# A change to a kernel

A Trainium2 kernel in raw Bass. Each change is traced through the code before it is run; then its result is given, and at the end why.

## The inputs

From the reference program:

~~~python
D_MODEL = 1024
BATCH = 1
SEQ = 512
DEPTH = 2
EPS = 1e-6
DA_HEADS = 8
DA_QK_DIM = 64
DA_V_DIM = 2 * DA_QK_DIM
DA_WIDTH = DA_HEADS * DA_V_DIM
Q_BLOCK = 128
ML_HEADS = 4
ML_QK_DIM = 128
ML_V_DIM = 256
ML_WIDTH = ML_HEADS * ML_V_DIM
ML_CHUNK = 128
CONV_WIDTH = 4
SG_GROUPS = 8
SG_CHUNK = 128
SG_WIDTH = 2 * D_MODEL
SG_GROUP_DIM = SG_WIDTH // SG_GROUPS
EVEN_SIZES = (
    DA_HEADS * 2 * DA_QK_DIM,
    DA_HEADS * 2 * DA_QK_DIM,
    DA_WIDTH,
    DA_WIDTH,
    2 * ML_HEADS * ML_QK_DIM,
    ML_WIDTH,
    ML_HEADS,
    ML_HEADS,
    ML_WIDTH,
    ML_WIDTH,
)
EVEN_IN = sum(EVEN_SIZES)
ODD_SIZES = (SG_WIDTH, SG_WIDTH, SG_WIDTH)
ODD_IN = sum(ODD_SIZES)
DEPTH_2 = 1
N_META = 16
CONV_WIDTH_2 = 3
D_CONV = D_MODEL
CONV_GROUPS = 16
SB_HEAD_DIM = 64
SB_HEADS = 16
D_ATTN = SB_HEADS * SB_HEAD_DIM
N_BRANCH = 2
D_IN = 3 * D_CONV + 3 * D_ATTN + N_BRANCH * D_MODEL
D_FF = 2816
RMS_EPS = 1e-6
_drawn_inputs = setup_inputs
def setup_inputs(seed=0):
    out = dict(first_inputs(seed))
    for name, value in second_inputs(seed + 1).items():
        if name != "x":
            out[name + "_2"] = value
    return out
def setup_inputs(seed=0):
    import zlib
    import numpy as np
    out = dict(_drawn_inputs(seed))
    spreads = {}
    factors = {'l0_b_igate': 64.0,
     'l0_conv_b': 3.16,
     'l0_lambda_q2': 5.565,
     'l0_lambda_k2': 27.493,
     'b_gate_2': 8.0,
     'l0_lambda_q1': 64.0,
     'l0_lambda_k1': 64.0}
    for name, (base, spread) in spreads.items():
        noise = np.random.default_rng([zlib.crc32(name.encode()), seed]).standard_normal(out[name].shape)
        drawn = base * np.exp(spread * noise) if base else spread * noise
        out[name] = __import__('jax').numpy.asarray(drawn.astype(out[name].dtype))
    for name, factor in factors.items():
        out[name] = (out[name] * factor).astype(out[name].dtype)
    return out
~~~

## The kernel

This version passes the check below. Parts that the changes do not touch are left out, as marked.

~~~python
import math
from contextlib import ExitStack
import concourse.bass as bass
from concourse import mybir
ALU = mybir.AluOpType
ACT = mybir.ActivationFunctionType
F32 = mybir.dt.float32
F32R = mybir.dt.float32r
BF16 = mybir.dt.bfloat16
AX_X = mybir.AxisListType.X
P = 128
EPS = 1e-6
# ... lines 13 to 30 left out
        self.start, self.per = self.base + self.n, per
# ... lines 32 to 41 left out
):
    _, T, D = x.shape
    KD = D // P
    NT = T // P
    NM = meta_tokens_2.shape[0]
    TF = NM + T
# ... lines 48 to 50 left out
    QD = l0_lambda_q1.shape[0]
    HD = D // (2 * QD)
    HM = l0_b_igate.shape[0]
    KW = l0_conv_w.shape[0]
    KF = w_down_2.shape[1] // P
# ... lines 56 to 62 left out
    O_0 = M_0 + 8 * HM
    V_0 = O_0 + 2 * KD
    U_0 = V_0 + 2 * KD
    R_0 = U_0 + 4 * KD
# ... lines 67 to 94 left out
    with ExitStack() as ctx:
        def sem(name):
            return ctx.enter_context(nc.semaphore(name))
        def sems(stage, names):
            return {n: sem(f"{stage}_{n}") for n in names.split()}
# ... lines 100 to 147 left out
        X = region(2 * KD * TF * 4)
        x_hi = sb(X, "x_hi", [P, KD, TF], F32R)
        x_lo = sb(X, "x_lo", [P, KD, TF], F32R)
        A = region(2 * KD * TA * 4)
        B = region(2 * KD * TA * 4)
# ... lines 153 to 166 left out
        y_hi = sb(again(A), "y_hi", [P, 2 * KD, T], F32R)
        y_lo = sb(again(B), "y_lo", [P, 2 * KD, T], F32R)
        ybuf = sb(again(X), "ybuf", [P, KD, TF])
# ... lines 170 to 189 left out
        zs = sb(w_, "zs", [P, 2, T])
# ... lines 191 to 223 left out
        s_lo = sb(again(A), "s_lo", [P, 2 * KD, T], F32R)
        s_hi = sb(again(B), "s_hi", [P, 2 * KD, T], F32R)
# ... lines 226 to 283 left out
        def bank(name, n=1):
            return ctx.enter_context(nc.psum_tensor(name, [P, n, 512], F32))
        pj = bank("pj", 2)
# ... lines 287 to 290 left out
        rb = bank("rb")
        banks = [pj[:, 0, :], pj[:, 1, :], zz[:, 0, :], zz[:, 1, :], tt[:, 0, :], oo[:, 0, :], aux[:, 0, :], rb[:, 0, :]]
        x_in = [sem(f"x_in{t}") for t in range(NT)]
        raw_in = [sem(f"raw_in{s}") for s in range(NSLOT)]
        hi_done = sem("hi_done")
        lo_done = sem("lo_done")
        tile_done = sem("tile_done")
# ... lines 298 to 304 stand in the diff
        ML = sems("mlstm", "conv_in conv silu_t qk v vturned vtok kturned ktok rows spread dmask enm products weights "
                           "update state den num tanh_o h square sums mean power diag spread_r tanh_z zs y yhi "
                           "ylo")
        SV = sems("spatial", "loaded masked turned half gelu sums mean power")
        SU = sems("gating", "gelu tanh z scaled mixed y yhi ylo")
        MX = sems("mix", "half q k v b c x g conv vturned vtok z log w a turned probsT pv o ychi yclo pc "
                         "meta_step ahi alo pa mhi mlo meta")
# ... lines 312 to 314 left out
        FF = sems("ffn", "half u conv gelu y yhi ylo sum turned copied")
# ... lines 316 to 327 left out
        def added(q):
            return (KD + 1) * ADDED.index(q)
        DOWN_ORDER = [KD - 2, KD - 1] + list(range(KD - 2))
        def weight_tile(w, c, r0=0):
            return w[r0:r0 + KD * P, bass.ds(c, P)].rearrange("(k p) n -> p k n", p=P)
        def column(name, k=0):
            r, at = col[name]
            return cols[r][:, bass.ds(at + k, 1)]
        block = ctx.enter_context(nc.Block())
        @block.sync
        def _(sp):
            for t in range(NT):
                sp.dma_start(xt[:, t, :], x[0, t * P:(t + 1) * P, :]).then_inc(x_in[t], 16)
            def fetch(n, it, per, src):
                slot, _ = weight_slot(n, it, per)
                sp.wait_ge(lo_done, n + per * it + 1)
                sp.dma_start(raw[:, slot], src).then_inc(raw_in[slot], 16)
            fetch(G_0, 0, 0, weight_tile(l0_w_in, MG))
            with sp.Fori(0, HD) as i:
# ... lines 347 to 353 left out
            with sp.Fori(0, KD // 2) as i:
                for b in range(4):
                    fetch(O_0 + b, i, 4, weight_tile(l0_w_out, i * (2 * P) + (b // 2) * P, (b % 2) * D))
# ... lines 357 to 359 left out
            with sp.Fori(0, KD) as i:
                for b in range(4):
                    fetch(U_0 + b, i, 4, weight_tile(l1_w_in, i * (2 * P) + ((b // 2) * P + (b % 2) * 4 * D)))
            with sp.Fori(0, KD // 2) as i:
                for b in range(4):
                    fetch(R_0 + b, i, 4, weight_tile(l1_w_out, i * (2 * P) + (b // 2) * P, (b % 2) * D))
# ... lines 366 to 383 left out
            for k in range(KD):
                sp.wait_ge(FF["copied"], k + 1)
# ... lines 386 to 389 left out
        def _(pool):
# ... lines 391 to 410 left out
            def power(mean, done, n, meta=0):
                pool.wait_ge(mean, n)
# ... lines 413 to 422 left out
            pool.wait_ge(ML["ylo"], 2 * HM)
            pool.wait_ge(N["summed"], 2)
# ... lines 425 to 434 left out
        def _(act):
            link = Chain(act, act_chain)
            def split(n, it=0, per=0):
                slot, turn = weight_slot(n, it, per)
                act.wait_ge(raw_in[slot], 16 * turn + 16)
                act.wait_ge(tile_done, n + per * it + 1)
                act.activation(w_hi[:, slot], raw[:, slot], ACT.Copy).then_inc(hi_done, 1)
            def finished(n, it=0, per=0):
                act.wait_ge(tile_done, n + per * it + NSLOT + 1)
            def squares(q, c0, c1, ready):
                for k in range(KD):
                    act.wait_ge(*ready(k))
                    if k >= 2:
                        if q in DIRECT:
                            act.wait_ge(N["columns"], KD * DIRECT.index(q) + k - 1)
                        else:
                            act.wait_ge(N["added"], added(q) + k)
                    act.activation(sq[:, k % 2, c0:c1], h[:, k, c0:c1], ACT.Square).then_inc(N["squared"], 1)
            def spread(q, meta=0, scale=1.0):
                act.wait_ge(N["spread"], q + 1)
                if meta:
                    act.activation(rbs[:, NM - meta:NM], aux[:, 0, 16:16 + meta], ACT.Copy, scale=scale)
                act.activation(rbs[:, NM:TF], rb[:, 0, :], ACT.Copy, scale=scale).then_inc(N["copied"], 1)
            def round_x(r, c0, c1):
                for k in range(KD):
                    act.wait_ge(N["scaled"], KD * r + k + 1)
                    act.activation(x_hi[:, k, c0:c1], xn[:, k % 2, c0:c1], ACT.Copy).then_inc(N["rounded"], 1)
# ... lines 462 to 477 left out
            act.activation(gate[:], pj[0:2 * HM, 0, :], ACT.Copy).then_inc(G["copied"], 1)
            act.wait_ge(G["copied"], 1)
# ... lines 480 to 502 left out
            def head(hd, par, proj=True, prev=True, prev2=True):
                for b in range(4):
# ... lines 505 to 513 left out
                    if b == 3 and prev2:
                        act.wait_ge(DA["y"], hd - 1)
                        act.activation(y_hi[:, bass.ds(hd - 2, 1), :], ysb[:].unsqueeze(1), ACT.Copy).then_inc(DA["yhi"], 1)
# ... lines 517 to 519 left out
                    if b < 2:
# ... lines 521 to 523 left out
                        act.activation((qT, kT)[b][:, par, :], pj[:, bk, :], ACT.Copy).then_inc(DA["qk"], 1)
                    elif b == 2:
# ... lines 526 to 528 left out
                        act.activation(vT[:], pj[:, bk, :], ACT.Copy).then_inc(DA["v"], 1)
                    else:
                        if prev:
                            act.wait_ge(DA["zs"], hd)
# ... lines 533 to 538 left out
            with act.Fori(0, HD // 2 - 1) as i:
                head(i * 2 + 2, 0)
                head(i * 2 + 3, 1)
            head(HD, 0, proj=False)
            head(HD + 1, 1, proj=False, prev=False)
            def ml_tail(hd):
                for v in range(2):
                    act.wait_ge(ML["y"], hd * 2 + (v + 1))
                    act.activation(y_hi[:, bass.ds(hd * 2 + (KD + v), 1), :], m_y[:, v:v + 1, :],
                                   ACT.Copy).then_inc(ML["yhi"], 1)
            def ml_head(hd, tail=True):
# ... lines 550 to 554 left out
                if tail:
                    act.wait_ge(ML["h"], hd * 2)
                finished(M_0, hd, 8)
                act.activation(m_cvin[:, 0, KW - 1:KW - 1 + T], bk(0), ACT.Copy).then_inc(ML["conv_in"], 1)
                if tail:
                    ml_tail(hd - 1)
                begin(1)
                finished(M_0 + 1, hd, 8)
                act.activation(m_cvin[:, 1, KW - 1:KW - 1 + T], bk(1), ACT.Copy).then_inc(ML["conv_in"], 1)
                act.wait_ge(ML["conv"], hd * 2 + 1)
                act.activation(m_tcv[:, 0, :], m_cvo[:, 0, :], ACT.Tanh, scale=0.5).then_inc(ML["silu_t"], 1)
                begin(2)
                act.wait_ge(ML["conv"], hd * 2 + 2)
                act.activation(m_tcv[:, 1, :], m_cvo[:, 1, :], ACT.Tanh, scale=0.5).then_inc(ML["silu_t"], 1)
                if tail:
                    act.wait_ge(ML["ylo"], hd * 2)
                finished(M_0 + 2, hd, 8)
                act.activation(m_vT[:, 0, :], bk(2), ACT.Copy).then_inc(ML["v"], 1)
                begin(3)
                act.wait_ge(ML["spread"], hd * 3 + 3)
                for c in range(NT):
                    ch = slice(c * P, (c + 1) * P)
                    ins = act.activation(m_kd[:, 1, c, :], zz[:, 0, ch], ACT.Exp,
                                         bias=acol[:, c, bass.ds(hd, 1)])
# ... lines 579 to 581 left out
                act.activation(m_vT[:, 1, :], bk(3), ACT.Copy).then_inc(ML["v"], 1)
# ... lines 583 to 593 left out
                act.wait_ge(ML["zs"], hd * 2 + 1)
                finished(M_0 + 7, hd, 8)
                act.activation(m_tr[:, 0, :], bk(7), ACT.Tanh, scale=0.5).then_inc(ML["tanh_z"], 1)
            ml_head(0, tail=False)
            with act.Fori(1, HM) as i:
                ml_head(i)
            ml_tail(HM - 1)
            def project(tile0, q, rounds):
                with act.Fori(0, rounds) as i:
                    for f in range(2):
# ... lines 604 to 612 stand in the diff
            spread(2)
            round_x(1, NM, TF)
            def v_unit(c, i):
                split(V_0 + c + AHEAD, i, 4)
                for b in range(2):
                    if b == 0:
                        act.wait_ge(SV["half"], i * 2 + (c // 2 + 1))
                    else:
                        finished(V_0 + c + 1, i, 4)
                    act.activation(gv[:, bass.ds(i * 4 + c, 2), 2 * b:2 * b + 2, :].rearrange("p f t n -> p t f n"),
                                   pj[:, b, :].rearrange("p (t f n) -> p t f n", t=2, f=2),
                                   ACT.Gelu_apprx_tanh).then_inc(SV["gelu"], 1)
# ... lines 625 to 628 left out
            def round_y(f):
                act.wait_ge(SU["y"], f + 1)
                act.activation(s_hi[:, bass.ds(f, 1), :], yb[:].unsqueeze(1), ACT.Copy).then_inc(SU["yhi"], 1)
            def uz(f, i, c, prev=True):
                split(U_0 + c + AHEAD, i, 4)
                if prev:
                    round_y(f - 1)
                finished(U_0 + c, i, 4)
                act.activation(ub[:], pj[:, (U_0 + c) % 2, :], ACT.Gelu_apprx_tanh).then_inc(SU["gelu"], 1)
                split(U_0 + c + 1 + AHEAD, i, 4)
                finished(U_0 + c + 1, i, 4)
                act.activation(zt[:], pj[:, (U_0 + c + 1) % 2, :], ACT.Tanh, scale=0.5).then_inc(SU["tanh"], 1)
# ... lines 641 to 646 left out
            project(R_0, 3, KD // 2)
            spread(3)
            squares(4, 0, TF, lambda k: (N["residual"], KD + k + 1))
            spread(4, NM)
# ... lines 651 to 665 left out
            def take(t, p, par, hf, first):
                if t == 0:
                    if not first and hf == 0:
                        act.wait_ge(MX["z"], (p - 1) * 8)
                    ins, done = act.activation(s_q[:, par, HALF[hf]], pj[:, hf, 0:HN], ACT.Copy, scale=QD ** -0.5), "q"
                elif t == 1:
                    ins, done = act.activation(s_k[:, par, FULL[hf]], pj[:, hf, 0:FN], ACT.Copy), "k"
                elif t == 2:
                    if hf == 0:
                        need(act, MX["vturned"], p)
                    ins, done = act.activation(s_v[:, FULL[hf]], pj[:, hf, 0:FN], ACT.Copy), "v"
                elif t == 3:
                    if hf == 0:
                        need(act, MX["conv"], p)
# ... lines 680 to 688 left out
            def round_o(k):
# ... lines 690 to 692 left out
                act.activation(a_hi[:, k, :], oT[:, k, :], ACT.Copy).then_inc(MX["ahi"], 1)
# ... lines 694 to 732 left out
            for k in range(KD):
                act.wait_ge(MX["conv"], NP)
                act.activation(c_hi[:, k, :], yc[:, k, :], ACT.Copy).then_inc(MX["ychi"], 1)
# ... lines 736 to 739 left out
            for f in range(KD):
# ... lines 741 to 744 left out
                act.activation(m_hi[:, f, :], gates[:, 1, f, :], ACT.Copy).then_inc(MX["mhi"], 1)
            for f in range(KD):
                split(W_0 + f + AHEAD)
                for hf in range(2):
# ... lines 749 to 753 left out
                    act.activation(ybufm[:, f, sl], pj[:, hf, 0:HN], ACT.Copy)
                    if f >= 2 and hf == 0:
                        act.wait_ge(N["added"], added(5) + f)
                    ins = act.activation(sq[:, f % 2, sl], pj[:, hf, 0:HN], ACT.Square)
                    ins.then_inc(N["squared"] if hf else MX["meta"], 1)
            spread(5, MA, 0.5)
            squares(6, A0, TF, lambda k: (N["residual"], 2 * KD + k + 1))
            spread(6, MA)
            round_x(3, A0, TF)
            def up(f, i, c, first=False):
                par = c // 2
                split(F_0 + c + AHEAD, i, 4)
                if not first:
                    act.wait_ge(FF["conv"], f - 1)
                for hf in range(2):
# ... lines 769 to 772 left out
                    act.activation(f_u[:, par, HALF[hf]], pj[:, hf, 0:HN], ACT.Copy).then_inc(FF["u"], 1)
                split(F_0 + c + 1 + AHEAD, i, 4)
                act.wait_ge(FF["conv"], f + 1)
                act.activation(f_g[:, par, :], f_c[:, par, :], ACT.Gelu_apprx_tanh).then_inc(FF["gelu"], 1)
            up(0, 0, 0, first=True)
            up(1, 0, 2, first=True)
# ... lines 779 to 781 left out
            def round_f(k, c):
# ... lines 783 to 785 left out
                act.activation(f_hi[:, c % 2, :], yf[:, bass.ds(k, 1), :].rearrange("p a t -> p (a t)"),
                               ACT.Copy).then_inc(FF["yhi"], 1)
# ... lines 788 to 799 left out
            for j, m in enumerate(DOWN_ORDER):
                act.wait_ge(FF["sum"], j + 1)
                if j >= 2:
                    act.wait_ge(N["added"], added(7) + j)
                act.activation(sq[:, j % 2, NM:TF], banks[m], ACT.Square).then_inc(N["squared"], 1)
            spread(7)
            for k in range(KD):
                act.wait_ge(FF["turned"], k + 1)
                act.activation(ob[:, :, k * P:(k + 1) * P], pj[:, k % 2, :].rearrange("p (t n) -> p t n", t=NT),
                               ACT.Copy).then_inc(FF["copied"], 1)
# ... lines 810 to 821 stand in the diff
                ins.then_inc(tile_done, 1)
            def xh(k):
                return x_hi[:, k, NM:TF]
            def xl(k):
                return x_lo[:, k, NM:TF]
            pe.wait_ge(S["consts"], 1)
            for t in range(NT):
# ... lines 829 to 833 left out
            pe.wait_ge(S["copied"], 1)
# ... lines 835 to 840 left out
            pe.wait_ge(S["copied"], KD)
# ... lines 842 to 844 left out
            def norm_sums(q, meta=0):
                pe.wait_ge(N["added"], added(q) + KD + 1)
# ... lines 847 to 852 left out
                ins.then_inc(N["summed"], 1)
            def block_sums(q, meta=0):
                for k in range(KD):
                    pe.wait_ge(N["squared"], KD * q + k + 1)
# ... lines 857 to 863 left out
                    ins.then_inc(N["columns"], 1)
                pe.wait_ge(N["columns"], KD * (DIRECT.index(q) + 1))
            def norm_spread(q, meta=0):
                pe.wait_ge(N["diag"], q + 1)
                if meta:
                    pe.matmul(aux[:, 0, 16:16 + meta], ones[0:meta, :], dg[0:meta, NT, 0:meta], start=True, stop=True)
                pe.matmul(rb[:, 0, :], ones[:], dg[:, 0:NT, :], start=True, stop=True).then_inc(N["spread"], 1)
# ... lines 871 to 874 left out
            def abreast(ready, products):
                pe.wait_ge(lo_done, products[-1][0] + NSLOT + 1)
                for k in range(KD):
                    ready(k)
                    for n, dst, hi, lo, tok, done in products:
                        slot, _ = weight_slot(n, 0, 0)
                        pe.matmul(dst, w_hi[:, slot, k, :], hi[:, k, tok], start=(k == 0), stop=False)
                        pe.matmul(dst, w_hi[:, slot, k, :], lo[:, k, tok], start=False, stop=False)
                        ins = pe.matmul(dst, w_lo[:, slot, k, :], hi[:, k, tok], start=False, stop=(k == KD - 1))
                        if k == KD - 1:
                            ins.then_inc(done, 1)
            pe.wait_ge(S["copied"], KD + 2)
# ... lines 887 to 899 left out
            def scores(hd, qt, par):
                j, n = hd * NT + qt, (qt + 1) * P
                if qt == 0:
                    pe.wait_ge(DA["qk"], hd * 2 + 2)
# ... lines 904 to 929 left out
            def head(hd, par, proj=True, prev=True, prev2=True):
                for b in range(4):
                    n = D_0 + b
                    def middle():
                        if b != 3:
                            return
                        if prev2:
                            pe.wait_ge(DA["diag"], hd - 1)
                            pe.matmul(rb[:, 0, :], ones[:], odg[:], start=True, stop=True).then_inc(DA["spread"], 1)
# ... lines 939 to 945 left out
                    if proj and (b or prev):
                        if b == 0:
                            need(pe, DA["v"], hd)
                        elif b == 1:
                            if prev:
                                pe.wait_ge(DA["zs"], hd)
                            else:
                                pe.wait_ge(G["copied"], 1)
                        else:
                            pe.wait_ge(DA["qk"], hd * 2 + (b - 1))
                        product(n, hd, 4, pj[:, n % 2, :], xh, xl, middle=middle)
                    elif not proj:
                        middle()
                        if prev and b in (1, 3):
                            pe.wait_ge(DA["v"] if b == 1 else DA["zs"], HD)
# ... lines 961 to 988 left out
            def ml_spread(hd):
                pe.wait_ge(ML["diag"], hd + 1)
                pe.matmul(rb[:, 0, :], ones[:], m_dg[:], start=True, stop=True).then_inc(ML["spread_r"], 1)
            def ml_head(hd, tail=True):
# ... lines 993 to 996 left out
                def v_turn(v, dst):
                    def turn():
# ... lines 999 to 1001 left out
                        for t in range(NT):
                            ins = pe.transpose(dst[:, 0, t * P:(t + 1) * P], m_vT[:, v, t * P:(t + 1) * P], ident[:])
                        ins.then_inc(ML["vturned"], 1)
                    return turn
                if tail:
                    pe.wait_ge(ML["zs"], hd * 2 - 1)
                    proj(0, lambda: ml_spread(hd - 1))
                    pe.wait_ge(ML["zs"], hd * 2)
                    proj(1)
                pe.wait_ge(ML["rows"], hd + 1)
                pe.matmul(tt[:, 0, :], ones[0:HM, :], m_rows[:, 0, :], start=True, stop=True).then_inc(ML["spread"], 1)
                pe.matmul(oo[:, 0, :], ones[0:HM, :], m_rows[:, 1, :], start=True, stop=True).then_inc(ML["spread"], 1)
# ... lines 1014 to 1017 left out
                ins.then_inc(ML["spread"], 1)
                pe.wait_ge(ML["conv_in"], hd * 2 + 1)
                proj(2)
                pe.wait_ge(ML["qk"], hd * 2 + 2)
# ... lines 1022 to 1035 left out
                for c, dst in enumerate((zz, tt, oo)):
                    pe.matmul(dst[:, 0, 0:VW], m_kd[:, 0, c, :], m_v[:, c, :], start=True,
# ... lines 1038 to 1057 left out
                    proj(b)
                pe.wait_ge(ML["square"], hd * 2 + 2)
                for v in range(2):
                    for t in range(NT):
                        ins = pe.matmul(aux[:, 0, t:t + 1], m_sq[:, v, t * P:(t + 1) * P], ones[:, 0:1],
                                        start=(v == 0 and t == 0), stop=(v == 1), skip_group_check=True)
                ins.then_inc(ML["sums"], 1)
# ... lines 1065 to 1071 stand in the diff
                            n = tile0 + 2 * f + b
# ... lines 1073 to 1088 stand in the diff
            norm_spread(2)
            pe.wait_ge(SV["masked"], 1)
            for g in range(SG):
                ins = pe.transpose(zz[:, g // NT, (g % NT) * P:(g % NT + 1) * P], wsp[:, g, :], ident[:])
            ins.then_inc(SV["turned"], 1)
            for b, dst in enumerate((tt, oo)):
                ins = pe.matmul(dst[:, 0, :], ones[0:1, :], brow[:, b * NT:(b + 1) * NT, :], start=True, stop=True)
            ins.then_inc(SV["turned"], 1)
            def v_first():
                slot, _ = weight_slot(V_0, 0, 0)
                pe.wait_ge(lo_done, V_0 + NSLOT + 2)
                pe.wait_ge(N["squared"], 3 * KD)
                for k in range(KD):
                    pe.wait_ge(N["split"], KD + k + 1)
                    for t in range(NT):
                        dst = pj[:, t // 2, (t % 2) * 2 * P:(t % 2 + 1) * 2 * P]
                        tok = slice(NM + t * P, NM + (t + 1) * P)
                        pe.matmul(dst, x_hi[:, k, tok], w_hi[:, slot:slot + 2, k, :], start=(k == 0 and t % 2 == 0),
                                  stop=False, skip_group_check=True)
                        pe.matmul(dst, x_lo[:, k, tok], w_hi[:, slot:slot + 2, k, :], start=False, stop=False,
                                  skip_group_check=True)
                        ins = pe.matmul(dst, x_hi[:, k, tok], w_lo[:, slot:slot + 2, k, :], start=False,
# ... lines 1111 to 1114 left out
            def v_unit(c, i):
# ... lines 1116 to 1118 left out
                for t in range(NT):
                    dst = pj[:, t // 2, (t % 2) * 2 * P:(t % 2 + 1) * 2 * P]
                    tok = slice(NM + t * P, NM + (t + 1) * P)
                    if t % 2 == 0:
                        pe.wait_ge(SV["gelu"], i * 4 + (c - 1 + t // 2))
                    for k in range(KD):
                        pe.matmul(dst, x_hi[:, k, tok], w_hi[:, slot:slot + 2, k, :], start=(k == 0), stop=False)
                        pe.matmul(dst, x_lo[:, k, tok], w_hi[:, slot:slot + 2, k, :], start=False, stop=False)
                        ins = pe.matmul(dst, x_hi[:, k, tok], w_lo[:, slot:slot + 2, k, :], start=False,
# ... lines 1128 to 1136 left out
            def uz(f, i, c, first=False):
                if first:
                    pe.wait_ge(SV["gelu"], 2 * KD)
                else:
                    pe.wait_ge(SU["gelu"], f)
                product(U_0 + c, i, 4, pj[:, (U_0 + c) % 2, :], xh, xl)
                if not first:
                    pe.wait_ge(SU["z"], f)
                product(U_0 + c + 1, i, 4, pj[:, (U_0 + c + 1) % 2, :], xh, xl)
                pe.wait_ge(SU["scaled"], f + 1)
                for t in range(NT):
                    ins = pe.matmul(zz[:, c // 2, t * P:(t + 1) * P], gvs[:, c // 2, t, :], wspT[:, bass.ds(i, 1), :],
                                    start=True, stop=True)
                ins.then_inc(SU["mixed"], 1)
            uz(0, 0, 0, first=True)
            uz(1, 0, 2)
# ... lines 1153 to 1160 stand in the diff
            norm_spread(4, NM)
            def halves(n, it, per, half_done, hi, lo, at, width, free, ready=None, middle=None):
                if ready:
                    for hf in range(2):
                        free(hf)
                    toks = [slice(at + hf * width, at + (hf + 1) * width) for hf in range(2)]
                    abreast(ready, [(n, pj[:, hf, 0:width], hi, lo, toks[hf], tile_done if hf else half_done)
                                    for hf in range(2)])
                    return
                slot, _ = weight_slot(n, it, per)
                pe.wait_ge(lo_done, n + per * it + NSLOT + 1)
                for hf in range(2):
                    free(hf)
                    if hf and middle:
                        middle()
                    tok = slice(at + hf * width, at + (hf + 1) * width)
                    dst = pj[:, hf, 0:width]
                    for k in range(KD):
                        pe.matmul(dst, w_hi[:, slot, k, :], hi[:, k, tok], start=(k == 0), stop=False)
                        pe.matmul(dst, w_hi[:, slot, k, :], lo[:, k, tok], start=False, stop=False)
                        ins = pe.matmul(dst, w_lo[:, slot, k, :], hi[:, k, tok], start=False, stop=(k == KD - 1))
# ... lines 1182 to 1201 left out
            def item_values(pr, e, par):
                j, c, qt = pr * 8 + e, e // NT, e % NT
                r = slice(c * QD, (c + 1) * QD)
                dst = oo[r, 0, qt * P:(qt + 1) * P]
# ... lines 1206 to 1209 left out
                for k in range(qt + 1):
                    pe.matmul(dst, s_vt[:, par, k, r], s_aT[:, k, :], start=(k == 0), stop=False)
                pe.matmul(dst, s_vmp[:, par, r], s_aTm[:], start=False, stop=True).then_inc(MX["pv"], 1)
            def pair(p, par, kind="in", prev=True, prev2=True, first=False):
                for t in range(8):
                    def free(hf):
                        if kind == "conv":
# ... lines 1217 to 1220 left out
                        elif t == 0:
                            if not first:
# ... lines 1223 to 1236 left out
                    if kind == "in":
                        ready = (lambda k: pe.wait_ge(N["split"], 2 * KD + k + 1)) if first and t == 0 else None
                        at, width = (0, FN) if t in (1, 2) else (A0, HN)
                        halves(P_0 + t, p, 8, MX["half"], x_hi, x_lo, at, width, free, ready=ready,
                               middle=turn_v if t == 3 else None)
                    else:
                        ready = (lambda k: pe.wait_ge(MX["yclo"], k + 1)) if t == 0 else None
# ... lines 1244 to 1296 left out
            for f in range(KD):
# ... lines 1298 to 1302 left out
                halves(A_0 + f, 0, 0, MX["half"], a_hi, a_lo, 0, HN, free,
                       ready=None if f else last_item)
            for f in range(KD):
                def free(hf):
# ... lines 1307 to 1310 left out
                    else:
                        pe.wait_ge(N["squared"], 5 * KD + f)
                halves(W_0 + f, 0, 0, MX["half"], m_hi, m_lo, 0, HN, free,
                       ready=None if f else (lambda k: pe.wait_ge(MX["mlo"], k + 1)))
# ... lines 1315 to 1336 left out
            def down(n, i, c):
                slot, _ = weight_slot(N_0 + c, i, 4)
                pe.wait_ge(lo_done, n + (N_0 + NSLOT + 1))
                pe.wait_ge(FF["ylo"], n + 1)
                first, last = isinstance(n, int) and n == 0, isinstance(n, int) and n == KF - 1
# ... lines 1342 to 1359 left out
            for k in range(KD):
                pe.wait_ge(N["residual"], 3 * KD + k + 1)
                if k >= 2:
                    pe.wait_ge(FF["copied"], k - 1)
# ... lines 1364 to 1367 left out
        def _(dve):
# ... lines 1369 to 1372 left out
            def split(n, it=0, per=0):
                slot, _ = weight_slot(n, it, per)
                dve.wait_ge(hi_done, n + per * it + 1)
                dve.tensor_tensor(w_lo[:, slot], raw[:, slot], w_hi[:, slot].bitcast(F32),
                                  ALU.subtract).then_inc(lo_done, 1)
            def add_squares(q, k, c0, c1):
                dve.wait_ge(N["squared"], k + KD * q + 1)
                dve.wait_ge(N["added"], k + (added(q) + 1))
                dve.tensor_tensor(acc[:, c0:c1], acc[:, c0:c1], sq[:, k % 2, c0:c1],
                                  ALU.add).then_inc(N["added"], 1)
            def mean_squares(q, meta=0, scale=1.0 / D):
                if q not in DIRECT:
                    dve.wait_ge(N["summed"], ADDED.index(q) + 1)
                else:
                    dve.wait_ge(N["columns"], KD * (DIRECT.index(q) + 1))
                if meta:
                    dve.tensor_scalar(ms[0:meta, NT:NT + 1], aux[0:meta, 0, NT:NT + 1], scale, EPS, ALU.mult, ALU.add)
                dve.tensor_scalar(ms[:, 0:NT], aux[:, 0, 0:NT], scale, EPS, ALU.mult, ALU.add).then_inc(N["mean"], 1)
                dve.wait_ge(N["power"], q + 1)
# ... lines 1392 to 1398 left out
            def scale_x(q, r, name, c0, c1):
                dve.wait_ge(N["copied"], q + 1)
                for k in range(KD):
                    if k >= 2:
                        dve.wait_ge(N["split"], KD * r + k - 1)
                    dve.scalar_tensor_tensor(xn[:, k % 2, c0:c1], h[:, k, c0:c1], column(name, k), rbs[:, c0:c1],
                                             ALU.mult, ALU.mult).then_inc(N["scaled"], 1)
# ... lines 1406 to 1408 left out
            def rest_x(r, k, c0, c1):
                dve.wait_ge(N["rounded"], KD * r + k + 1)
                dve.tensor_tensor(x_lo[:, k, c0:c1], xn[:, k % 2, c0:c1], x_hi[:, k, c0:c1].bitcast(F32),
                                  ALU.subtract).then_inc(N["split"], 1)
            def residual(q, r, name, c0, c1, src=lambda k: ybuf[:, k, NM:TF]):
                dve.wait_ge(N["copied"], q + 1)
                for k in range(KD):
                    link(dve.scalar_tensor_tensor(xn[:, k % 2, c0:c1], src(k), column(name, k), rbs[:, c0:c1],
                                                  ALU.mult, ALU.mult))
                    dve.tensor_tensor(h[:, k, c0:c1], h[:, k, c0:c1], xn[:, k % 2, c0:c1],
                                      ALU.add).then_inc(N["residual"], 1)
            dve.memset(acc[:], 0.0).then_inc(N["added"], 1)
            for k in range(KD):
                dve.wait_ge(S["turned"], k + 1)
                dve.tensor_copy(h[:, k, NM:TF], banks[k]).then_inc(S["copied"], 1)
# ... lines 1424 to 1427 left out
            dve.tensor_copy(h[:, :, 0:NM], pj[:, 0, 0:KD * NM].rearrange("p (k t) -> p k t", k=KD)).then_inc(S["copied"], 1)
# ... lines 1429 to 1431 left out
            ins.then_inc(S["copied"], 1)
# ... lines 1433 to 1438 left out
            dve.wait_ge(S["copied"], KD + 2)
# ... lines 1440 to 1450 left out
            def gate_steps(b):
                if b == 0:
                    dve.wait_ge(G["copied"], 1)
# ... lines 1454 to 1498 left out
            def head(hd, par, proj=True, prev=True, prev2=True):
                for b in range(4):
# ... lines 1501 to 1516 left out
                    if b == 2 and prev2:
# ... lines 1518 to 1520 left out
                        dve.tensor_scalar(ms[:, 0:NT], aux[:, 0, 0:NT], 1.0 / P, EPS, ALU.mult,
                                          ALU.add).then_inc(DA["mean"], 1)
                        dve.wait_ge(DA["power"], hd - 1)
                        diagonals(odg, DA["diag"])
                    if b == 3 and prev2:
                        dve.wait_ge(DA["spread"], hd - 1)
                        link(dve.scalar_tensor_tensor(ysb[:], o_sb[:], gda[:], rb[:, 0, :], ALU.mult, ALU.mult))
                        dve.tensor_tensor(ysb[:], ysb[:], zs[:, par, :], ALU.mult).then_inc(DA["y"], 1)
                        dve.wait_ge(DA["yhi"], hd - 1)
                        dve.tensor_tensor(y_lo[:, bass.ds(hd - 2, 1), :], ysb[:].unsqueeze(1),
                                          y_hi[:, bass.ds(hd - 2, 1), :].bitcast(F32),
                                          ALU.subtract).then_inc(DA["ylo"], 1)
                    if b == 3 and proj:
# ... lines 1534 to 1538 left out
                        dve.scalar_tensor_tensor(zs[:, par, :], tz[:], 1.0, pj[:, (D_0 + 3) % 2, :], ALU.add,
                                                 ALU.mult).then_inc(DA["zs"], 1)
# ... lines 1541 to 1544 left out
            with dve.Fori(0, HD // 2 - 1) as i:
# ... lines 1546 to 1548 left out
            link.done(HD // 2 - 1)
            head(HD, 0, proj=False)
            head(HD + 1, 1, proj=False, prev=False)
            QSCALE = P ** -0.5
            def ml_tail(hd):
                dve.wait_ge(ML["spread_r"], hd + 1)
                for v in range(2):
                    link(dve.scalar_tensor_tensor(m_y[:, v, :], m_h[:, v, :], gml[:, v:v + 1], rb[:, 0, :], ALU.mult,
                                                  ALU.mult))
                    dve.tensor_tensor(m_y[:, v, :], m_y[:, v, :], m_zs[:, v, :], ALU.mult).then_inc(ML["y"], 1)
                for v in range(2):
                    blk = bass.ds(hd * 2 + (KD + v), 1)
                    dve.wait_ge(ML["yhi"], hd * 2 + (v + 1))
                    dve.tensor_tensor(y_lo[:, blk, :], m_y[:, v:v + 1, :], y_hi[:, blk, :].bitcast(F32),
                                      ALU.subtract).then_inc(ML["ylo"], 1)
            def conv(hd, c):
                blk = hd + c * HM
                dve.wait_ge(ML["conv_in"], hd * 2 + (c + 1))
                link(dve.tensor_scalar(m_cvo[:, c, :], m_cvin[:, c, KW - 1:KW - 1 + T], column("cw0", blk + (KW - 1) * KD),
                                       column("cb0", blk), ALU.mult, ALU.add))
                for j in range(KW - 1):
                    ins = dve.scalar_tensor_tensor(m_cvo[:, c, :], m_cvin[:, c, j:j + T], column("cw0", blk + j * KD),
                                                   m_cvo[:, c, :], ALU.mult, ALU.add)
                    if j < KW - 2:
                        link(ins)
                ins.then_inc(ML["conv"], 1)
            def silu(hd, c):
                dve.wait_ge(ML["silu_t"], hd * 2 + (c + 1))
                dve.scalar_tensor_tensor((m_qT, m_kT)[c][:], m_tcv[:, c, :], 1.0, m_cvo[:, c, :], ALU.add,
                                         ALU.mult).then_inc(ML["qk"], 1)
# ... lines 1579 to 1600 stand in the diff
                dve.wait_ge(ML["products"], hd + 1)
                dve.wait_ge(ML["dmask"], hd + 1)
                dve.scalar_tensor_tensor(m_qw[:, 1, :], zz[:, 1, :], 0.25 * QSCALE,
                                         m_kd[:, 1].rearrange("p a b -> p (a b)"), ALU.mult,
                                         ALU.mult).then_inc(ML["weights"], 1)
                dve.wait_ge(ML["kturned"], hd + 1)
                for c in range(NT):
                    ins = dve.tensor_scalar(m_kd[:, 0, c, :], aux[:, 0, c * P:(c + 1) * P], wcol[:, c, bass.ds(hd, 1)],
# ... lines 1609 to 1638 left out
                for v in range(2):
                    dve.wait_ge(ML["tanh_z"], hd * 2 + (v + 1))
                    dve.scalar_tensor_tensor(m_zs[:, v, :], m_tr[:, 0, :], 1.0, pj[:, (M_0 + 6 + v) % 2, :], ALU.add,
                                             ALU.mult).then_inc(ML["zs"], 1)
                dve.wait_ge(ML["sums"], hd + 1)
                dve.tensor_scalar(ms[:, 0:NT], aux[:, 0, 0:NT], 0.25 / (2 * P), EPS, ALU.mult,
                                  ALU.add).then_inc(ML["mean"], 1)
                dve.wait_ge(ML["power"], hd + 1)
                diagonals(m_dg, ML["diag"])
            dve.wait_ge(DA["ylo"], HD)
            ml_head(0, tail=False)
# ... lines 1650 to 1653 left out
            ml_tail(HM - 1)
            def project(tile0, q, rounds):
                dve.memset(acc[:], 0.0).then_inc(N["added"], 1)
                with dve.Fori(0, rounds) as i:
                    for f in range(2):
                        for b in range(2):
                            split(tile0 + 2 * f + b + AHEAD, i, 4)
                        dve.wait_ge(N["squared"], i * 2 + (KD * q + f + 1))
                        dve.wait_ge(N["added"], i * 2 + (added(q) + f + 1))
                        dve.tensor_tensor(acc[:, NM:TF], acc[:, NM:TF], sq[:, f, NM:TF], ALU.add).then_inc(N["added"], 1)
            project(O_0, 1, KD // 2)
            mean_squares(1)
            residual(1, 0, "post0", NM, TF)
# ... lines 1667 to 1673 left out
            def v_unit(c, i):
                split(V_0 + c + AHEAD, i, 4)
                for b in range(2):
                    dve.wait_ge(SV["gelu"], i * 4 + (c + b + 1))
# ... lines 1678 to 1691 left out
            dve.tensor_scalar(ms[:, 0:NT], vsum[:], 1.0 / (2 * D), EPS, ALU.mult, ALU.add).then_inc(SV["mean"], 1)
            dve.wait_ge(SV["power"], 1)
            def rest_y(f):
                dve.wait_ge(SU["yhi"], f + 1)
                dve.tensor_tensor(s_lo[:, bass.ds(f, 1), :], yb[:].unsqueeze(1), s_hi[:, bass.ds(f, 1), :].bitcast(F32),
                                  ALU.subtract).then_inc(SU["ylo"], 1)
            def uz(f, i, c, prev=True):
# ... lines 1699 to 1701 left out
                dve.tensor_tensor(gvs[:, c // 2], gv[:, bass.ds(f, 1), :, :].rearrange("p a t n -> p (a t) n"),
                                  rstd[:, 0:NT].unsqueeze(2).to_broadcast([P, NT, P]), ALU.mult).then_inc(SU["scaled"], 1)
                split(U_0 + c + 1 + AHEAD, i, 4)
                dve.wait_ge(SU["tanh"], f + 1)
                dve.scalar_tensor_tensor(zt[:], zt[:], 1.0, pj[:, (U_0 + c + 1) % 2, :], ALU.add,
                                         ALU.mult).then_inc(SU["z"], 1)
                dve.wait_ge(SU["z"], f + 1)
                link(dve.scalar_tensor_tensor(zt[:], zt[:], 0.5, ub[:], ALU.mult, ALU.mult))
                dve.wait_ge(SU["mixed"], f + 1)
# ... lines 1711 to 1713 left out
                dve.tensor_tensor(yb[:], vb[:], zt[:], ALU.mult).then_inc(SU["y"], 1)
# ... lines 1715 to 1722 left out
            project(R_0, 3, KD // 2)
            mean_squares(3)
            residual(3, 1, "post1", NM, TF)
# ... lines 1726 to 1728 left out
            def finished(n, it=0, per=0):
                dve.wait_ge(tile_done, n + per * it + NSLOT + 1)
# ... lines 1731 to 1745 left out
            def copy_o(pr):
                dve.wait_ge(MX["pv"], pr * 8 + 8)
                dve.tensor_copy(oT[:, bass.ds(pr, 1), MA:TA], oo[:, 0:1, :]).then_inc(MX["o"], 1)
# ... lines 1749 to 1769 left out
            def pair(p, par, kind="in", prev=True, prev2=True):
                for t in range(8):
# ... lines 1772 to 1774 left out
                        copy_turned(p - 1, t - 2)
                    if t == 0 and prev2:
                        weights(p - 2, 7)
                    if t > 0 and prev:
                        weights(p - 1, t - 1)
                    if t == 2 and prev2:
# ... lines 1781 to 1789 stand in the diff
                            else:
                                finished(C_0 + t)
                            gated(0, t, hf, MX["pc"])
                        meta_queries(t)
                        for k in ROUND_O[t]:
                            rest_o(k)
                        continue
                    split(P_0 + t + AHEAD, p, 8)
                    if t == 2:
                        dve.wait_ge(MX["q"], p * 2 + 1)
                        dve.wait_ge(MX["k"], p * 2 + 1)
                        dve.tensor_copy(s_qm[:, bass.ds(p, 1), :], s_q[:, par:par + 1, 0:MA])
                        dve.tensor_copy(s_km[:, bass.ds(p, 1), :], s_k[:, par:par + 1, 0:NM])
                    if t == 3:
# ... lines 1804 to 1806 left out
                        dve.tensor_copy(s_vm[:, bass.ds(p, 1), :], rb[0:NM, 0:1, 0:P])
# ... lines 1808 to 1818 left out
                    if t == 6:
# ... lines 1820 to 1826 left out
                        dve.tensor_tensor(yc[:, bass.ds(p, 1), :], cv[:].unsqueeze(1), cb[:].unsqueeze(1),
                                          ALU.mult).then_inc(MX["conv"], 1)
# ... lines 1829 to 1832 left out
            def rest_conv(k):
                dve.wait_ge(MX["ychi"], k + 1)
                dve.tensor_tensor(c_lo[:, k, :], yc[:, k, :], c_hi[:, k, :].bitcast(F32),
                                  ALU.subtract).then_inc(MX["yclo"], 1)
            pair(0, 0, prev=False, prev2=False)
            pair(1, 1, prev2=False)
            with dve.Fori(0, NP // 2 - 1) as i:
                link.loop(i, 2 * (8 * 2 + KW2))
# ... lines 1841 to 1847 stand in the diff
            copy_turned(NP - 1, 7)
            copy_o(NP - 1)
            rest_o(KD - 1)
            def rest_merged(f):
                dve.wait_ge(MX["mhi"], f + 1)
                dve.tensor_tensor(m_lo[:, f, :], gates[:, 1, f, :], m_hi[:, f, :].bitcast(F32),
                                  ALU.subtract).then_inc(MX["mlo"], 1)
# ... lines 1855 to 1867 left out
            dve.memset(acc[:], 0.0).then_inc(N["added"], 1)
# ... lines 1869 to 1872 left out
            residual(5, 2, "post2", A0, TF, lambda k: ybufm[:, k, A0:TF])
            mean_squares(6, MA)
            scale_x(6, 3, "pre3", A0, TF)
            def up(f, i, c, first=False):
                par = c // 2
                split(F_0 + c + AHEAD, i, 4)
                if not first:
                    dve.wait_ge(FF["gelu"], f - 1)
# ... lines 1881 to 1890 left out
                ins.then_inc(FF["conv"], 1)
                split(F_0 + c + 1 + AHEAD, i, 4)
                dve.wait_ge(FF["gelu"], f + 1)
                finished(F_0 + c + 1, i, 4)
                dve.tensor_tensor(yf[:, bass.ds(f, 1), :], f_g[:, par:par + 1, :], zz[:, par:par + 1, :],
                                  ALU.mult).then_inc(FF["y"], 1)
            up(0, 0, 0, first=True)
            up(1, 0, 2, first=True)
# ... lines 1899 to 1903 left out
            def rest_f(k, c):
                dve.wait_ge(FF["yhi"], k + 1)
                dve.tensor_tensor(f_lo[:, c % 2, :], yf[:, bass.ds(k, 1), :].rearrange("p a t -> p (a t)"),
                                  f_hi[:, c % 2, :].bitcast(F32), ALU.subtract).then_inc(FF["ylo"], 1)
# ... lines 1908 to 1919 left out
            dve.memset(acc[:], 0.0).then_inc(N["added"], 1)
            for j, m in enumerate(DOWN_ORDER):
                if j < 2:
                    dve.wait_ge(N["squared"], KD * 7 + j + 1)
# ... lines 1924 to 1951 left out
~~~

## The check

Each version is built for the chip and then run in the instruction-level simulator with its race detector on. The run must end, and the outputs must be finite and agree with the reference within bounds. A version can fail by a data race, a semaphore race, a deadlock, NaN or inf, wrong values, a read of memory that it has not written, or a refusal by the build. The simulator fills memory that was never written with NaN and refuses most reads of bytes that still belong to an earlier tile. The race detector takes semaphore waits and drains, with what follows from them, as order. Queue order serves between TensorE's matmuls and transposes, except in the row-tile case below; on another engine it does not order a compute instruction's write after an earlier compute instruction's read, whatever the distance. It also counts as data races, when nothing orders them, two engines on one PSUM bank and 32-partition quadrant, reads included; two matmuls from different row tiles of one tiling mode into one bank and quadrant; and two Pool instructions in which different Q7 cores both read or both write the same 16 partitions, the cores being counted from each operand's start partition. A wait on an engine's compute instruction covers its earlier compute instructions. Most reads of SBUF or PSUM bytes last written under another tensor's name are refused, padding included.

## Change 1, to the kernel above

~~~diff
--- before.py
+++ after.py
@@ -298,7 +298,7 @@
         act_chain = sem("act_chain")
         dve_chain = sem("dve_chain")
         S = sems("setup", "rows_in first_in meta_in zeros consts ones turned copied lam_step")
-        N = sems("norm", "squared added columns summed mean power diag spread copied scaled rounded split residual")
+        N = sems("norm", "squared taken added columns summed mean power diag spread copied scaled rounded split residual")
         G = sems("gates", "copied moved_f f log rows_a w turned cols")
         DA = sems("diff", "qk v vturned vtok tanh zs scores nmax exp probs turned probsT pv square o sums mean power "
                           "diag spread y yhi ylo")
@@ -604,9 +604,10 @@
                         for b in range(2):
                             split(tile0 + 2 * f + b + AHEAD, i, 4)
                         finished(tile0 + 2 * f + 1, i, 4)
-                        act.activation(ybuf[:, bass.ds(i * 2 + f, 1), NM:TF], pj[:, f:f + 1, :], ACT.Copy)
                         act.wait_ge(N["added"], i * 2 + (added(q) + f))
                         act.activation(sq[:, f, NM:TF], pj[:, f, :], ACT.Square).then_inc(N["squared"], 1)
+                        act.activation(ybuf[:, bass.ds(i * 2 + f, 1), NM:TF], pj[:, f:f + 1, :],
+                                       ACT.Copy).then_inc(N["taken"], 1)
             project(O_0, 1, KD // 2)
             spread(1)
             squares(2, NM, TF, lambda k: (N["residual"], k + 1))
@@ -810,12 +811,14 @@
         @block.tensor
         def _(pe):
             pe.sem_inc(tile_done, NSLOT)
-            def product(n, it, per, dst, hi, lo, first=True, last=True, middle=None):
+            def product(n, it, per, dst, hi, lo, first=True, last=True, middle=None, ready=None):
                 slot, _ = weight_slot(n, it, per)
                 pe.wait_ge(lo_done, n + per * it + NSLOT + 1)
                 for k in range(KD):
                     if k == KD // 2 and middle:
                         middle()
+                    if ready:
+                        ready(k)
                     pe.matmul(dst, w_hi[:, slot, k, :], hi(k), start=(first and k == 0), stop=False)
                     pe.matmul(dst, w_hi[:, slot, k, :], lo(k), start=False, stop=False)
                     ins = pe.matmul(dst, w_lo[:, slot, k, :], hi(k), start=False, stop=(last and k == KD - 1))
@@ -1065,7 +1068,7 @@
             ml_head(0, tail=False)
             with pe.Fori(1, HM) as i:
                 ml_head(i)
-            def project(tile0, q, banks_free, hi, lo):
+            def project(tile0, q, banks_free, hi, lo, ready, middle=None):
                 def run(i, first):
                     for f in range(2):
                         for b in range(2):
@@ -1073,16 +1076,17 @@
                             if first and b == 0:
                                 banks_free(f)
                             elif b == 0:
-                                pe.wait_ge(N["squared"], i * 2 + (KD * q + f - 1))
+                                pe.wait_ge(N["taken"], i * 2 + (KD * (q // 2) + f - 1))
                             product(n, i, 4, pj[:, f, :], lambda k: hi[:, b * KD + k, :],
-                                    lambda k: lo[:, b * KD + k, :], first=(b == 0), last=(b == 1))
+                                    lambda k: lo[:, b * KD + k, :], first=(b == 0), last=(b == 1),
+                                    middle=middle if first and f == 0 and b == 0 else None,
+                                    ready=(lambda k: ready(b * KD + k)) if first and f == 0 else None)
                 run(0, True)
                 with pe.Fori(1, KD // 2) as i:
                     run(i, False)
-            ml_spread(HM - 1)
-            pe.wait_ge(ML["ylo"], 2 * HM)
-            pe.wait_ge(DA["ylo"], HD)
-            project(O_0, 1, lambda f: pe.wait_ge(ML["zs"], 2 * HM), y_hi, y_lo)
+            project(O_0, 1, lambda f: pe.wait_ge(ML["zs"], 2 * HM), y_hi, y_lo,
+                    lambda k: pe.wait_ge(DA["ylo"], HD) if k < KD else pe.wait_ge(ML["ylo"], k - KD + 1),
+                    middle=lambda: ml_spread(HM - 1))
             norm_sums(1)
             norm_spread(1)
             block_sums(2)
@@ -1153,8 +1157,8 @@
             with pe.Fori(1, KD) as i:
                 uz(i * 2, i, 0)
                 uz(i * 2 + 1, i, 2)
-            pe.wait_ge(SU["ylo"], 2 * KD)
-            project(R_0, 3, lambda f: None, s_hi, s_lo)
+            project(R_0, 3, lambda f: pe.wait_ge(SU["z" if f == (U_0 + 1) % 2 else "gelu"], 2 * KD), s_hi, s_lo,
+                    lambda k: pe.wait_ge(SU["ylo"], k + 1))
             norm_sums(3)
             norm_spread(3)
             block_sums(4, NM)
@@ -1579,22 +1583,23 @@
             def ml_head(hd, tail=True):
                 def begin(b):
                     split(M_0 + b + AHEAD, hd, 8)
-                if tail:
-                    ml_tail(hd - 1)
                 begin(0)
                 for r, row in enumerate((g_iw, g_mt, g_nm)):
                     ins = dve.tensor_scalar(m_rows[:, r, :], row[:], ident[0:HM, bass.ds(hd, 1)], None, ALU.mult)
                 ins.then_inc(ML["rows"], 1)
                 dve.memset(m_cvin[:, :, 0:KW - 1], 0.0)
                 dve.memset(m_v[:, :, 2 * P:VW], 1.0)
+                conv(hd, 0)
+                if tail:
+                    ml_tail(hd - 1)
                 begin(1)
-                conv(hd, 0)
+                conv(hd, 1)
                 silu(hd, 0)
                 begin(2)
-                conv(hd, 1)
                 silu(hd, 1)
                 begin(3)
                 dve.wait_ge(ML["spread"], hd * 3 + 1)
+                dve.wait_ge(ML["qk"], hd * 2 + 1)
                 dve.tensor_copy(decay[:], tt[:, 0, P - 1:T:P])
                 dve.scalar_tensor_tensor(m_qw[:, 0, :], m_qT[:], 0.5 * QSCALE, tt[:, 0, :], ALU.mult,
                                          ALU.mult).then_inc(ML["weights"], 1)
@@ -1781,9 +1786,6 @@
                         copy_o(p - 2)
                     if kind == "conv":
                         split(C_0 + t + AHEAD)
-                        if t == 0:
-                            for k in range(1, KD):
-                                rest_conv(k)
                         for hf in range(2):
                             if hf == 0:
                                 dve.wait_ge(MX["half"], 8 * NP + t + 1)
@@ -1841,7 +1843,8 @@
                 pair(i * 2 + 2, 0)
                 pair(i * 2 + 3, 1)
             link.done(NP // 2 - 1)
-            rest_conv(0)
+            for k in range(KD):
+                rest_conv(k)
             pair(NP, 0, "conv")
             copy_turned(NP - 1, 6)
             weights(NP - 1, 7)
~~~

### Trace

1. Hunks in order.
 - `N` gains one semaphore, `taken`.
 - ACT `project`: the Square (into `sq`, inc `squared`) moves ahead of the Copy into `ybuf`, which now incs `taken`. Banks `pj[:, 0/1]`.
 - `product` gains a per-k `ready`.
 - PE `project` gains `ready` and `middle`; the bank wait moves from `squared` to `taken`.
 - O_0 call: `ml_spread(HM - 1)` becomes `middle` (bank `rb`); the `ylo` waits become per-k.
 - R_0 call: `SU["ylo"]` becomes per-k, and `banks_free` waits on `SU["z"]`/`SU["gelu"]`.
 - DVE `ml_head`: `conv(hd,0)` ahead of `ml_tail(hd-1)`, `conv(hd,1)` ahead of `silu(hd,0)`, new wait on `ML["qk"]`.
 - DVE mix: all eight `rest_conv` calls come before `pair(NP, 0, "conv")`.

2. `taken` counts. Tile j = 2i+f reuses the bank of tile j-2, so it needs j-1 Copies in this project. The wait is `i * 2 + (KD * (q // 2) + f - 1)`. For q=1 the base is 0: i=1,f=0 waits 1, i=1,f=1 waits 2, i=3,f=1 waits 6. For q=3 the base is 8, exactly the Copies of the first project (4 rounds of 2). The last trip waits 14. The Square of the same tile is earlier on ACT, so a wait on the Copy covers it. Only ACT increments `taken`. The counts close.

3. Did something use `squared` as proof that `ybuf` was filled or the bank free? `residual` waits `N["copied"]`, incremented by ACT's `spread`, which follows every Copy. The next writer of `pj` after O_0 is `v_first`, which waits `pe.wait_ge(N["squared"], 3 * KD)`; that count needs ACT's `squares(2)`, later than the Copies. After R_0 the first pair waits `N["split"]` at 17 or more, behind ACT's `round_x` of that norm. The adder in DVE needs only `sq`. `sq[:, f]` is still overwritten only after `N["added"]` reaches added(q)+j, one memset plus j-1 additions. Closed.

4. `product` with `ready`: inside `run`, `lambda k: ready(b*KD + k)` is called during the same `product` call, so b has its current value. It is passed for f=0 of the first round, for b=0 and b=1, giving k = 0..15. PE has then passed every wait before f=1, so later tiles need none.

5. O_0 readiness. Blocks 0..7 of `y_lo` come from the diff heads (HD = 1024/128 = 8), and the wait is `DA["ylo"], HD`. Blocks 8..15 are `hd * 2 + (KD + v)`, written in order with one `ylo` each; k=8 waits 1 and k=15 waits 8 = 2*HM. `y_hi` is written by ACT before `yhi`, on which DVE waits before that `ylo`. Every operand is therefore ordered.

6. Can the delayed `ml_spread` deadlock? DVE's `ml_tail(HM-1)` waits `spread_r` HM, given at k=4 of tile O_0. That tile needs `zs` 8, `DA["ylo"]` and the split of O_0. The last head's `begin(b)` runs through M_0+7+AHEAD, one short of O_0+AHEAD, so with AHEAD at least 1 it is split there. `ML["diag"]` 4 precedes `ml_tail` on DVE and needs only sums already issued by PE and the Pool power. Tile O_0+1 waits per k on `ylo`, which follows `spread_r`, and no cycle returns to PE. The matmul into `rb` sits between steps of a group in `pj`; the Trainium skill's PSUM page makes a `first_mm` clear bits only in its own bank, so the open group keeps its bits. `rb`'s previous reader, DVE in `ml_head(HM-1)`, is earlier on DVE than diag HM. Closed.

7. Pool waits `ML["ylo"]` 8 and then `N["summed"]` 2, the latter after the whole project. Nothing there moves ahead.

8. R_0 banks. The u tile is in `pj[:, U_0 % 2]` (c is 0 or 2), read by ACT with `SU["gelu"]`. The z tile is in the other bank, read by ACT's tanh and then by DVE with `SU["z"]`, which waits for `SU["tanh"]`. Both counters rise once per f over 16 f's, so 2*KD = 16 is the last. `f == (U_0 + 1) % 2` picks z for the z bank. Per k, `SU["ylo"]` k+1 matches `s_lo` block k from `rest_y(k)`; `s_hi` precedes it through `yhi`. Closed.

9. DVE `ml_head`, progress at hd=1. DVE: begin(0), rows, memsets, then `conv(1,0)` waits `conv_in` 3. ACT posts that after `ML["h"]` 2 and tile M_0+8, whose middle `ml_spread(0)` needs diag 1, already given. ACT then enters `ml_tail(0)` waiting `y` 1; DVE reaches it right after `conv(1,0)`. ACT begins 1, posts `conv_in` 4, takes `conv` 3, tanhs, begins 2 and waits `conv` 4. DVE splits begin(1), runs `conv(1,1)` on `conv_in` 4 and posts `conv` 4, then takes `silu_t` 3. No wait points backwards. hd=0 skips the tails and hd=3 repeats the pattern.

10. Does the earlier `rows`/`m_v` work overrun hd-1? The old `ml_tail` waited `spread_r` first. DVE however waited `ML["sums"]` hd at the end of the previous head, and on PE that follows the spreads and the `m_v` products. PE writes `tt` and `oo` after `rows`; DVE's earlier reads are covered by that wait, ACT's by the `tanh_z` wait that DVE made.

11. `rb` is read by `ml_tail(hd-1)` after `rows` now. Could PE rewrite it early? The next `ml_spread` waits diag hd+1. Value turns follow `ML["v"]`, which ACT posts after `ML["ylo"], hd * 2`. Both still follow the tail.

12. Read-after-write on DVE. The memset of `m_cvin[:, :, 0:KW-1]` now directly precedes `conv(hd,0)`. Its first op reads only columns from KW-1; it is linked, and the link covers the memset before tap j=0 reads it (`Chain` itself is left out). `m_cvo` of the previous head was read by `silu`, ordered through `qk`, `products` and DVE's wait on them. Links per iteration are unchanged in number. `m_qT`, once covered by `conv(hd,1)`'s links, is now covered by `dve.wait_ge(ML["qk"], hd * 2 + 1)`, met by silu 0's own in-order increment. Whether `m_cvo` shares bytes with `m_h`, `m_y` or `m_zs` is in left-out lines; nothing printed shows it.

13. `rest_conv`. The old code already waited `ychi` 1 at this point. ACT then issues the other seven `c_hi` Copies, each waiting only `MX["conv"]` NP, already reached. The work that the `rest_conv` calls now precede, `weights(NP-2, 7)` and the split among it, is not needed by those Copies. PE's `yclo` waits are met sooner. The placing of `c_lo` is left out, but block 0 was already written here.

14. Weighing: no printed line leaves an access unordered, and no count is off. The riskiest new access is `conv(hd,0)` overwriting `m_cvo` while `ml_tail(hd-1)` is pending; `ML["products"]` closes the known readers, and only unseen aliasing remains, along with the semaphore total. The version is forecast to pass.

Verdict before the run: it passes the check (chance of passing: 82 in 100).

### Result

The version passed the check.

## Why change 1 passed

A near version failed with a data race:

~~~text
PsumBankConflict: PSUM bank conflict (core 0): Activation READ(pj) and the earlier PE WRITE(pj) both use PSUM bank 0, partitions 0-31, and nothing orders them: the earlier instruction is PE instruction #4223 and engine Activation is only synchronized with PE instructions through #4217.
Prior Instruction I-5554 :  PE Matmult out=[dt.float32@pj_set:[[1024, 128], [1, 512]]] in=[dt.float32r@s_lo_142_set:[[8192, 128], [1, 512]], dt.float32r@w_hi_80_set:[[4096, 128], [1, 128]]] start_tensor_calc=False stop_tensor_calc=False tile_size=(128, 128) tile_position=(0, 0) 
[cut]
~~~

From that version to this one:

~~~diff
--- before.py
+++ after.py
@@ -1158,5 +1158,5 @@
                 uz(i * 2, i, 0)
                 uz(i * 2 + 1, i, 2)
-            project(R_0, 3, lambda f: pe.wait_ge(SU["gelu"] if f == 0 else SU["z"], 2 * KD), s_hi, s_lo,
+            project(R_0, 3, lambda f: pe.wait_ge(SU["z" if f == (U_0 + 1) % 2 else "gelu"], 2 * KD), s_hi, s_lo,
                     lambda k: pe.wait_ge(SU["ylo"], k + 1))
             norm_sums(3)
~~~

The change drops the wait on all of `SU["ylo"]` (`2 * KD`) before R_0, so R_0's first matmul into `pj` bank 0 needs its own proof that the last gating reader is done. The u tile goes to `pj[:, (U_0 + c) % 2, :]`, read by ACT's Gelu (`SU["gelu"]`). The z tile goes to the other bank, read by ACT's Tanh and by DVE, whose `SU["z"]` increment follows `SU["tanh"]`. The line `SU["z" if f == (U_0 + 1) % 2 else "gelu"]` picks the counter by bank; both reach 16.

The near version used `SU["gelu"] if f == 0 else SU["z"]`, right only if z were in bank 1. Its message has Activation READ of bank 0 against a PE write reading `s_lo`, so bank 0 holds z, `U_0` is odd, and `gelu` said nothing of the Tanh. The per-k `SU["ylo"]` wait at k=0 asks only for 1. The reader is likely the last Tanh: after #4217 come four mixing matmuls and then R_0's first two, of which the second, with `s_lo`, would be #4223.

The rule, two engines unordered on one bank and quadrant, comes from the message; the Trainium skill's PSUM page says the chip raises an error when two such accesses happen at the same time.

The trace in hindsight. The forecast was right. Step 8 decided the near version's place: it matched each bank to its last reader without needing the parity of `U_0`. It was not ranked as the riskiest access, though; step 14 named `m_cvo`.

Step 6 has a false count: "runs through M_0+7+AHEAD, one short of O_0+AHEAD". At hd=3 with 8 tiles per head the last split would be M_0+31+AHEAD, and O_0 is M_0+32, so the conclusion of one short stands. Step 12 is also loose in saying that the `m_cvin` memset "now directly precedes `conv(hd,0)`": the memset of `m_v` stands between them, which does not change its argument.

Steps 6, 11, 12 and 13 rested partly on left-out lines: AHEAD and the later `begin` calls, the value-turn waits, `Chain`, and the places of `m_cvo` and `c_lo`. The pass settles these doubts for the simulator only.

To carry over. When a change replaces one broad wait before a shared PSUM bank by per-bank waits, work out from the tile index which bank each earlier tile used, and wait on the counter of that bank's last reader.
